# A change to a kernel

A Trainium2 kernel in raw Bass. Each change is traced through the code before it is run; then its result is given, and at the end why.

## The inputs

From the reference program:

~~~python
D_MODEL = 1024
BATCH = 1
SEQ = 256
DEPTH = 2
CHUNK = 64
N_META = 16
NORM_EPS = 1e-6
HEAD_DIM = 64
MIX_WIDTH = D_MODEL
ATTN_HEADS = MIX_WIDTH // 2 // HEAD_DIM
KV_HEADS = ATTN_HEADS // 4
Q_PER_KV = ATTN_HEADS // KV_HEADS
ATTN_Q = ATTN_HEADS * HEAD_DIM
ATTN_KV = KV_HEADS * HEAD_DIM
ATTN_COLS = ATTN_Q + 2 * ATTN_KV
WINDOW = 128
WINDOW_CHUNKS = WINDOW // CHUNK
RWKV_HEADS = MIX_WIDTH // 4 // HEAD_DIM
RWKV_W = RWKV_HEADS * HEAD_DIM
W_RANK = 64
A_RANK = 64
G_RANK = 128
RWKV_COLS = 3 * RWKV_W + W_RANK + A_RANK + G_RANK
GN_EPS = 64e-5
CONV_CH = MIX_WIDTH - ATTN_Q - RWKV_W
CONV_K = 31
CONV_COLS = 2 * CONV_CH
IN_COLS = ATTN_COLS + RWKV_COLS + CONV_COLS
PEER_HEADS = 8
N_KEYS = 128
N_EXPERTS = N_KEYS * N_KEYS
PEER_TOPK = 16
PEER_QDIM = 256
PEER_HALF = PEER_QDIM // 2
PEER_BLOCK = 256
kernel_name = "hymba_rwkv7_conformer_swa_peer_trunk"
_drawn_inputs = setup_inputs
def setup_inputs(seed: int = 0) -> dict:
    key = jax.random.key(seed)
    ks = iter(jax.random.split(key, 40))
    nrm = lambda shape, scale: jax.random.normal(next(ks), shape, jnp.float32) * scale
    return {
        "x": nrm((BATCH, SEQ, D_MODEL), 1.0),
        "meta": nrm((N_META, D_MODEL), 1.0),
        "norm1_g": 1.0 + nrm((DEPTH, D_MODEL), 0.02),
        "w_in": nrm((DEPTH, D_MODEL, IN_COLS), D_MODEL ** -0.5),
        "q_norm_g": 1.0 + nrm((DEPTH, HEAD_DIM), 0.02),
        "k_norm_g": 1.0 + nrm((DEPTH, HEAD_DIM), 0.02),
        "attn_sinks": nrm((DEPTH, ATTN_HEADS), 0.5),
        "rwkv_mu": 0.5 + nrm((DEPTH, RWKV_COLS), 0.2),
        "rwkv_w0": -1.0 + nrm((DEPTH, RWKV_W), 0.5),
        "rwkv_w_lora": nrm((DEPTH, W_RANK, RWKV_W), 0.1),
        "rwkv_a0": nrm((DEPTH, RWKV_W), 0.1),
        "rwkv_a_lora": nrm((DEPTH, A_RANK, RWKV_W), 0.5 * A_RANK ** -0.5),
        "rwkv_g_lora": nrm((DEPTH, G_RANK, RWKV_W), G_RANK ** -0.5),
        "rwkv_k_k": 0.85 + nrm((DEPTH, RWKV_W), 0.05),
        "rwkv_k_a": 1.0 + nrm((DEPTH, RWKV_W), 0.05),
        "rwkv_r_k": nrm((DEPTH, RWKV_HEADS, HEAD_DIM), 0.1),
        "rwkv_gn_g": 1.0 + nrm((DEPTH, RWKV_W), 0.02),
        "rwkv_gn_b": nrm((DEPTH, RWKV_W), 0.02),
        "conv_w": nrm((DEPTH, CONV_K, CONV_CH), CONV_K ** -0.5),
        "conv_b": nrm((DEPTH, CONV_CH), 0.02),
        "conv_ln_g": 1.0 + nrm((DEPTH, CONV_CH), 0.02),
        "conv_ln_b": nrm((DEPTH, CONV_CH), 0.02),
        "w_out": nrm((DEPTH, MIX_WIDTH, D_MODEL), 0.5 * MIX_WIDTH ** -0.5),
        "norm2_g": 1.0 + nrm((DEPTH, D_MODEL), 0.02),
        "peer_wq": nrm((DEPTH, D_MODEL, PEER_HEADS * PEER_QDIM), D_MODEL ** -0.5),
        "peer_keys": nrm((DEPTH, PEER_HEADS, 2, N_KEYS, PEER_HALF), PEER_HALF ** -0.5),
        "peer_u": nrm((DEPTH, N_EXPERTS, D_MODEL), D_MODEL ** -0.5),
        "peer_v": nrm((DEPTH, N_EXPERTS, D_MODEL), PEER_HEADS ** -0.5),
    }
def setup_inputs(seed=0):
    import zlib
    import numpy as np
    out = dict(_drawn_inputs(seed))
    spreads = {}
    factors = {'q_norm_g': 3.131,
     'k_norm_g': 3.554,
     'rwkv_k_k': 21.988,
     'rwkv_gn_b': 2.805,
     'conv_ln_b': 2.776,
     'attn_sinks': 64.0}
    for name, (base, spread) in spreads.items():
        noise = np.random.default_rng([zlib.crc32(name.encode()), seed]).standard_normal(out[name].shape)
        drawn = base * np.exp(spread * noise) if base else spread * noise
        out[name] = __import__('jax').numpy.asarray(drawn.astype(out[name].dtype))
    for name, factor in factors.items():
        out[name] = (out[name] * factor).astype(out[name].dtype)
    return out
~~~

## The kernel

This version passes the check below. Parts that the changes do not touch are left out, as marked.

~~~python
from contextlib import ExitStack
import numpy as np
import concourse.bass as bass
from concourse import mybir
ALU = mybir.AluOpType
ACT = mybir.ActivationFunctionType
AX = mybir.AxisListType
F32 = mybir.dt.float32
F32R = mybir.dt.float32r
U32 = mybir.dt.uint32
P = 128
D = 1024
DC = D // P
SEQ = 256
NMETA = 16
T = SEQ + NMETA
DEPTH = 2
HD = 64
NORM_EPS = 1e-6
GN_EPS = 64e-5
CHUNK = 64
ZR, ZCU, ZCG, ZQ, ZK, ZV = 0, 8, 10, 12, 16, 17
NZ = 18
NOUT = D // P
NCH = -(-T // CHUNK)
PAD = NCH * CHUNK - T
TP = NCH * CHUNK
LEVELS = (1, 2, 4, 8, 16, 32)
CONV_K = 31
CPAD = CONV_K - 1
AH = 8
PH = 8
NKEYS = 128
TOPK = 16
NQ = PH * 2
TILES = ((0, NMETA), (NMETA, P), (NMETA + P, P))
NT = len(TILES)
NEG = -3.0e38
FAR = 1.0e30
VEC = dict(norm1=(0, 8), norm2=(8, 8), qg=(16, 1), kg=(17, 1), mu=(18, 8), w0=(26, 2), a0=(28, 2), k_k=(30, 2),
           k_a=(32, 2), r_k=(34, 2), gn_g=(36, 2), gn_b=(38, 2), conv_b=(40, 2), ln_g=(42, 2), ln_b=(44, 2),
           conv_w=(46, 2 * CONV_K), sink=(46 + 2 * CONV_K, AH))
NVEC = 46 + 2 * CONV_K + AH
RES = dict(ident=(0, P), ones=(P, P), iota=(2 * P, P), norm_eps=(3 * P, 1), gn_eps=(3 * P + 1, 1))
NRES = 3 * P + 2
MIX = {}
NMIX = 0
# ... lines 48 to 51 left out
WR = 4
AHEAD = WR - 2
NPROJ = NZ + NOUT + NQ
NU0 = NPROJ
NV0 = NU0 + NKEYS
NW = NV0 + NKEYS
OHT = 4
class Layer:
    def __init__(self, l):
# ... lines 61 to 63 left out
        self.steps = self.nt // OHT
        self.split = NKEYS - self.steps
        self.quiet = 56 if not self.last else 40
        self.tiles = [x for x in TILES if x[0] >= self.t0]
        if 2 * self.nt <= 512:
            self.gate_banks = (0, 1)
            self.out_at = [[(4 + c // 2, (c % 2) * self.nt, 0, self.nt)] for c in range(DC)]
        else:
            self.gate_banks = (0, 0)
            self.out_at = [[(1 + c, 0, 0, self.nt)] for c in range(DC - 1)]
            rest = 512 - self.nt
            self.out_at.append([(1, self.nt, 0, rest), (2, self.nt, rest, self.nt - rest)])
        assert self.split % WR == 0 and self.quiet % WR == 0 and self.quiet <= self.split
LAYERS = [Layer(l) for l in range(DEPTH)]
G0 = [sum(2 * LAYERS[m].steps for m in range(l)) for l in range(DEPTH + 1)]
SC0 = [sum(4 * len(LAYERS[m].tiles) for m in range(l)) for l in range(DEPTH)]
A0 = [sum(2 * len(LAYERS[m].tiles) for m in range(l)) for l in range(DEPTH + 1)]
KEYS_OF = (NMETA, 144, 208)
V_TILES = (("z", 0, P, (0, 0)), ("z", P, 16, (0, 1)), ("vcat", 0, P, (1, 0)), ("vcat", P, 80, (1, 1)))
Q2_AT = [(1, 0, 0, T), (2, 0, 0, T), (7, 0, 0, T), (0, 0, 0, T), (1, T, 0, 512 - T), (2, T, 512 - T, 2 * T - 512)]
WARM = dict(prepare=48, gram=8, level=4, update=0, x=0, u=0, norm=30)
PE_STEPS = 7
SLOPES = [2.0 ** (-8.0 * (h + 1) / AH) for h in range(AH)]
def constants():
    res = np.zeros((P, NRES), np.float32)
    res[:, 0:P] = np.eye(P)
    res[:, P:2 * P] = 1.0
    res[:, 2 * P:3 * P] = np.arange(P)[None]
    res[:, 3 * P] = NORM_EPS
    res[:, 3 * P + 1] = GN_EPS
    mix = np.zeros((P, NMIX), np.float32)
    def put(name, a):
        a = np.asarray(a, np.float32)
        mix[:a.shape[0], MIX[name][0]:MIX[name][0] + MIX[name][1]] = a.reshape(a.shape[0], -1)
    p = np.arange(P)
    put("blk", p[:, None] // HD == p[None] // HD)
    s, t = np.arange(CHUNK)[:, None], np.arange(CHUNK)[None]
    both = lambda a: np.concatenate([a, a], 0)
    put("mask4", both(np.stack([s < t, s <= t, s < t, s <= t], 1)))
    put("id2", both(s == t))
    cross = lambda b, r, c: (r // (2 * b) == c // (2 * b)) & ((r // b) % 2 == 1) & ((c // b) % 2 == 0)
    put("negm1", both(-1.0 * cross(1, s, t)))
    put("negm1T", both(-1.0 * cross(1, t, s)))
    put("mT", np.stack([np.kron(np.eye(2), cross(b, t, s)) for b in LEVELS[1:]], 1))
    put("distM", np.abs(np.arange(NMETA)[:, None] - np.arange(NMETA)[None]))
    def dist(q0, keys):
        q = q0 + np.arange(P)[:, None]
        k = np.asarray(keys)[None]
        qc, kc = (q - NMETA) // CHUNK, (k - NMETA) // CHUNK
        ok = (k < NMETA) | ((kc <= qc) & (kc >= qc - 1))
        return np.where(ok, np.abs(q - k), FAR)
    put("distA", dist(NMETA, range(0, 144)))
    put("distB", dist(NMETA + P, list(range(16)) + list(range(80, 272))))
    return res, mix
class Link:
    def __init__(self, eng, sem):
        self.eng, self.sem, self.n = eng, sem, 0
    def __call__(self, ins):
        ins.then_inc(self.sem, 1)
        self.n = self.n + 1
        self.eng.wait_ge(self.sem, self.n)
class Arena:
    def __init__(self, tensor, start=0):
        self.t, self.at = tensor, start
    def take(self, n, parts=P):
        a = self.t[0:parts, self.at:self.at + n]
        self.at += n
        assert self.at <= self.t.shape[1], self.at
        return a
def splits(n):
    return [(a, min(P, n - a)) for a in range(0, n, P)]
def bc(ap, axis, n):
    a = ap.unsqueeze(axis)
    shape = list(a.shape)
    shape[axis] = n
    return a.broadcast_to(shape)
def trunk(nc, h0, vec, res_c, mix_c, lora_c, keys_c, w_c, u_c, v_c, out):
    with ExitStack() as ctx:
        def sb(name, cols, dt=F32, parts=P):
            return ctx.enter_context(nc.sbuf_tensor(name, [parts, cols], dt))
        def twice(raw, low, cols):
            with nc.sbuf_tensor(raw, [P, cols], F32) as a:
                pass
            return a, sb(low, cols, F32R)
        def sem(name):
            return ctx.enter_context(nc.semaphore(name))
# ... lines 150 to 161 left out
        ps = ctx.enter_context(nc.psum_tensor("ps", [P, 8, 512], F32))
# ... lines 163 to 175 left out
        def res(name):
            a, n = RES[name]
            return res_t[:, a:a + n]
        ident, ones, iota = res("ident"), res("ones"), res("iota")
        def vcol(l, name, i=0, parts=slice(0, P)):
            a = VEC[name][0] + i
            return vecs[parts, l, a:a + 1]
        A = Arena(arena_t)
# ... lines 184 to 191 left out
        def two(n=T):
            return A.take(2 * n).rearrange("p (j t) -> p j t", j=2)
# ... lines 194 to 204 left out
        B = Arena(cat_t, 4 * T)
# ... lines 206 to 216 left out
        def diag(a):
            return a.rearrange("p (j c t) -> p j c t", j=2, c=NCH)
        DIAG = 2 * NCH * P
# ... lines 220 to 224 left out
        A.at = matrices
        gram = A.take(NCH * 2 * 4 * CHUNK).rearrange("p (c j m t) -> p c j m t", c=NCH, j=2, m=4)
        cm_d, tt_d, xm_d = (diag(A.take(DIAG)) for _ in range(3))
        vkb = A.take(NCH * 3 * 2 * P).rearrange("p (c m j n) -> p c m j n", c=NCH, m=3, j=2)
# ... lines 229 to 236 left out
        Z = Arena(z_t)
# ... lines 238 to 259 left out
        def mix(name, parts=P):
            a, n = MIX[name]
            return mix_m[0:parts, a:a + n]
# ... lines 263 to 342 left out
        s_al = sem("act_link")
        def after(steps):
            next(steps, None)
        def groups(l):
            for i, (s, q) in enumerate((s, q) for s in range(NT) if TILES[s] in LAYERS[l].tiles for q in range(2)):
                yield A0[l] + i, s, q, KEYS_OF[s], kcat if s == 2 else qn[:, 4, :]
        block = ctx.enter_context(nc.Block())
        @block.sync
# ... lines 351 to 354 left out
            def load(l, n, src, it=0):
                slot = (l * NW + n) % WR
                if l or n >= WR:
                    sp.wait_ge(s_use, l * NW + n - WR + 1 + WR * it)
                sp.dma_start(wraw_t[:, slot * D:(slot + 1) * D], src).then_inc(s_w[slot], 16)
# ... lines 360 to 385 left out
            def low(l, n, it=0):
                at = (l * NW + n) % WR * D
                slot = slice(at, at + D)
                pool.wait_ge(s_hi, l * NW + n + 1 + WR * it)
                g.tensor_tensor(wlo_t[:, slot], wraw_t[:, slot], whi_t[:, slot].bitcast(F32),
                                ALU.subtract).then_inc(s_lo, 1)
            def lows(l, n0, n1):
                whole = (n1 - n0) // WR
                with pool.Fori(0, whole) as it:
                    for j in range(WR):
                        low(l, n0 + j, it)
                for n in range(n0 + whole * WR, n1):
                    low(l, n)
# ... lines 399 to 422 left out
        def _(act):
# ... lines 424 to 426 left out
            def asked():
                req[0] += 1
                act.wait_ge(s_ar, req[0])
            def root(a, pieces=None, scale=1.0, eps=0.0):
                for dst, src in pieces or ((a, a),):
                    ins = nc.scalar.activation(dst, src, ACT.Sqrt, scale=scale, bias=eps)
                return ins
            def rsqrt(a, pieces=None, scale=1.0, eps=0.0):
                for dst, src in pieces or ((a, a),):
                    ins = nc.scalar.activation(dst, src, ACT.Ln, scale=scale, bias=eps)
                link(ins)
                return nc.scalar.activation(a, a, ACT.Exp, scale=-0.5)
            def norm_scale(l, k):
                act.wait_ge(s_ss, 2 * l + k + 1)
                root(var, ((var, ps[:, 0, 0:T]),), 1.0 / D, res("norm_eps")).then_inc(s_rs, 1)
            def high(l, n, it=0):
                if n >= NW:
                    l, n = l + 1, n - NW
                if l == DEPTH:
                    return
                slot = (l * NW + n) % WR
                act.wait_ge(s_w[slot], 16 * it + 16 * ((l * NW + n) // WR + 1))
                if l or n >= WR:
                    act.wait_ge(s_use, l * NW + n - WR + 1 + WR * it)
                nc.scalar.copy(whi_t[:, slot * D:(slot + 1) * D],
                               wraw_t[:, slot * D:(slot + 1) * D]).then_inc(s_hi, 1)
            def x_high(l, k, src, t0=0):
                for c in range(DC):
                    if k == 1:
                        act.wait_ge(s_cat, l + 1)
                    else:
                        act.wait_ge(s_xn, (2 * l + k // 2) * DC + c + 1)
                    nc.scalar.copy(xh[:, c, t0:T], src[:, c, t0:T]).then_inc(s_xh, 1)
            def squares(l, k):
                if 2 * l + k:
                    act.wait_ge(s_hd, l) if k == 0 else act.wait_ge(s_ed, (l + 1) * NOUT)
                else:
                    act.wait_ge(s_h, 48)
                nc.scalar.activation(sq[:, :, :], h[:, :, :], ACT.Square).then_inc(s_sq, 1)
            def evacuate(l, n, dst, nt):
                high(l, n + AHEAD)
                act.wait_ge(s_use, l * NW + n + 1)
                nc.scalar.copy(dst, ps[:, 1 + n % 2, 0:nt]).then_inc(s_ea, 1)
            def blocks(dst, src):
                for q in range(2):
                    c = slice(q * HD, (q + 1) * HD)
                    ins = nc.scalar.activation(dst[..., c], src, ACT.Copy, scale=blk[:, q * HD:q * HD + 1])
                return ins
            def attention(l):
                yield
                act.wait_ge(s_q2s, l + 1)
                root(qn, [(qn[:, min(c, 4), t0:t0 + n], ps[:, bank, at:at + n])
                           for c, (bank, at, t0, n) in enumerate(Q2_AT)], 1.0 / HD,
                      res("norm_eps")).then_inc(s_qs, 1)
                for _ in range(6):
                    yield
                for n, s, q, nk, _ in groups(l):
                    q0, nq = TILES[s]
                    if q == 0:
                        yield
                        yield
                        act.wait_ge(s_te, n // 2 + 1)
                        pr = prob[0:nq, 0:AH * nk].rearrange("p (h k) -> p h k", h=AH)
                        for hh in range(AH):
                            nc.scalar.activation(pr[:, hh, :], pr[:, hh, :], ACT.Exp, bias=small[0:nq, 1, hh:hh + 1],
                                                 scale=HD ** -0.5, accum_out=small[0:nq, 2, hh:hh + 1])
                        nc.scalar.activation(small[0:nq, 3, :], small[0:nq, 3, :], ACT.Exp).then_inc(s_ted, 1)
                        yield
                        yield
                    yield
                    act.wait_ge(s_tp, n + 1)
                    if n:
                        act.wait_ge(s_to, n)
                    for b, (k0, kn) in enumerate(splits(nk)):
                        ins = nc.scalar.copy(pT[0:kn, b, :, 0:nq],
                                             ps[0:kn, 1 + b, :].rearrange("p (h n) -> p h n", h=4)[:, :, 0:nq])
                    ins.then_inc(s_tpc, 1)
                    yield
                    act.wait_ge(s_to, n + 1)
                    nc.scalar.copy(cat[q * HD:(q + 1) * HD, 0:4, q0:q0 + nq],
                                   ps[q * HD:(q + 1) * HD, 1, :].rearrange("p (h n) -> p h n",
                                                                           h=4)[:, :, 0:nq]).then_inc(s_toc, 1)
            for l in range(DEPTH):
                L = LAYERS[l]
                squares(l, 0)
                if l == 0:
                    for n in range(AHEAD):
                        high(0, n)
                norm_scale(l, 0)
# ... lines 516 to 546 left out
                for c in range(NCH):
                    act.wait_ge(s_tm, l * NCH + c + 1)
                    nc.scalar.copy(vkb[:, c, 0:2].rearrange("p m j n -> p (m j n)"), ps[:, 3 + 2 * (c % 2), :])
                    nc.scalar.copy(vkb[:, c, 2].rearrange("p j n -> p (j n)"),
                                   ps[:, 4 + 2 * (c % 2), 0:2 * P]).then_inc(s_tmc, 1)
                after(steps)
                after(steps)
                after(steps)
                act.wait_ge(s_grc, NCH * (l + 1))
                blocks(g0_d, gram[:, :, :, 0, :].rearrange("p c j t -> p j c t")).then_inc(s_g0, 1)
                for b in range(len(LEVELS) - 1):
                    for j in range(2):
                        act.wait_ge(s_x, 2 * (len(LEVELS) - 1) * l + 2 * b + j + 1)
                        src = ps[:, 3 + j, 0:NCH * CHUNK].rearrange("p (c t) -> p c t", c=NCH)
                        nc.scalar.copy(xm[:, j], src)
                        blocks(xm_d[:, j], src).then_inc(s_xc, 1)
                    after(steps)
                    after(steps)
                    after(steps)
                for c in range(NCH):
                    after(steps)
                    act.wait_ge(s_cy, NCH * l + c + 1)
                    nc.scalar.copy(yT[:, :, c * CHUNK:(c + 1) * CHUNK],
                                   ps[:, 6 + c % 2, 0:2 * CHUNK].rearrange("p (j t) -> p j t",
                                                                          j=2)).then_inc(s_yc, 1)
                    after(steps)
                act.wait_ge(s_pd, PE_STEPS * l + 4)
                root(t2[:, :, :], [(t2[:, j, :], ps[:, 3 + j, 0:T]) for j in range(2)], 1.0 / HD,
                      res("gn_eps")).then_inc(s_rs, 1)
                for _ in steps:
                    pass
                act.wait_ge(s_pd, PE_STEPS * l + 6)
                root(t3[:, 0, 0:T], ((t3[:, 0, 0:T], ps[:, 3, 0:T]),), 1.0 / (2 * P),
                      res("norm_eps")).then_inc(s_rs, 1)
                asked()
                nc.scalar.activation(t2[:, :, :], t1[:, :, :], ACT.Sigmoid).then_inc(s_ad, 1)
                act.wait_ge(s_toc, A0[l + 1])
# ... lines 584 to 599 left out
                def gelus(i0, i1):
                    with act.Fori(0, (i1 - i0) // WR) as it:
                        for j in range(WR):
                            high(l, NU0 + i0 + j + AHEAD, it)
                            act.wait_ge(s_use, l * NW + NU0 + i0 + j + 1 + WR * it)
                            nc.scalar.activation(hid[l][:, bass.ds(WR * it + (i0 + j), 1), :].squeeze(1),
                                                 ps[:, 1 + j % 2, 0:L.nt], ACT.Gelu_apprx_tanh).then_inc(s_gelu, 1)
# ... lines 607 to 612 left out
                def act_highs(i0, i1):
                    with act.Fori(0, (i1 - i0) // WR) as it:
                        for j in range(WR):
                            act.wait_ge(s_use, l * NW + NV0 + i0 + j - 1 + WR * it)
                            nc.scalar.copy(act_hi[:, j % 2, 0:L.nt],
                                           hid[l][:, bass.ds(WR * it + (i0 + j), 1), :].squeeze(1)).then_inc(s_ah, 1)
                            high(l, NV0 + i0 + j + AHEAD, it)
# ... lines 620 to 628 left out
        def _(pe):
            def mm(out_, lhsT, rhs, start, stop):
                return nc.tensor.matmul(out_, lhsT, rhs, start=start, stop=stop, skip_group_check=True)
            req = [0]
            def asked():
                req[0] += 1
                pe.wait_ge(s_pe, req[0])
            def warm(n, bank):
                for _ in range(n):
                    mm(ps[:, bank, 0:P], zero_t[:, :], zero_t[:, :], True, True)
            def square_sums(l, k):
                pe.wait_ge(s_sq, 2 * l + k + 1)
                for c in range(DC):
                    last = mm(ps[:, 0, 0:T], ones, sq[:, c, :], c == 0, c == DC - 1)
                last.then_inc(s_ss, 1)
            def tile(l, n, out_of, hi_of, lo_of, it=0, between=None):
                slot = (l * NW + n) % WR
                pe.wait_ge(s_lo, l * NW + n + 1 + WR * it)
                for c in range(DC):
                    if between and c == DC // 2:
                        between()
                    for o, w in out_of(c):
                        for k, (a, b) in enumerate(((whi, hi_of), (whi, lo_of), (wlo, hi_of))):
                            last = mm(o, a[:, slot, c, :], b(c, w), *flags(out_of, c, k))
                last.then_inc(s_use, 1)
            def flags(out_of, c, k):
                return (False, True) if out_of.keeps else (c == 0 and k == 0, c == DC - 1 and k == 2)
            def summed(bank, t0=0):
                def f(c):
                    return [(ps[:, bank, 0:T - t0], slice(t0, T))]
                f.keeps = False
                return f
            def project(l, n, t0=0, it=0):
                tile(l, n, summed(1 + n % 2, t0), lambda c, w: xh[:, c, w], lambda c, w: xl[:, c, w], it)
            def attention(l):
# ... lines 664 to 667 left out
                last.then_inc(s_q2s, 1)
                yield
                for _ in range(5):
                    yield
                pe.wait_ge(s_qk, l + 1)
                for s, (src, k0, nk, _) in enumerate(V_TILES):
                    a = z[:, ZV, 1 + k0:1 + k0 + nk] if src == "z" else vcat[:, k0:k0 + nk]
                    last = nc.tensor.transpose(ps[0:nk, 1 + s % 2, (s // 2) * P:(s // 2 + 1) * P], a, ident)
                last.then_inc(s_vk, 1)
                yield
                pe.wait_ge(s_vkc, l + 1)
                def scores(n, s, q, nk, kt):
                    r = slice(q * HD, (q + 1) * HD)
                    q0, nq = TILES[s]
                    for c in range(4):
                        last = mm(ps[0:nq, 1 + c // 2, (c % 2) * nk:(c % 2 + 1) * nk], qn[r, c, q0:q0 + nq],
                                  kt[r, 0:nk], True, True)
                    last.then_inc(s_ts, 1)
                for n, s, q, nk, kt in groups(l):
                    q0, nq = TILES[s]
                    if n > A0[l]:
                        pe.wait_ge(s_toc, n)
                    if q == 0:
                        scores(n, s, 0, nk, kt)
                        yield
                        pe.wait_ge(s_tsc, n + 1)
                        scores(n, s, 1, nk, kt)
                        yield
                        yield
                        yield
                        pe.wait_ge(s_tn, n // 2 + 1)
                    for b, (k0, kn) in enumerate(splits(nk)):
                        for c in range(4):
                            at = (4 * q + c) * nk + k0
                            last = nc.tensor.transpose(ps[0:kn, 1 + b, c * P:c * P + nq], prob[0:nq, at:at + kn],
                                                       ident[0:nq, 0:nq])
                    last.then_inc(s_tp, 1)
                    yield
                    pe.wait_ge(s_tpc, n + 1)
                    for c in range(4):
                        for b, (k0, kn) in enumerate(splits(nk)):
                            last = mm(ps[q * HD:(q + 1) * HD, 1, c * P:c * P + nq],
                                      vkey[0:kn, max(s, 1) - 1, b, q * HD:(q + 1) * HD], pT[0:kn, b, c, 0:nq],
                                      b == 0, k0 + kn == nk)
                    last.then_inc(s_to, 1)
                    yield
            def x_split(l, k):
                pe.wait_ge(s_xl, (3 * l + k + 1) * DC)
            for l in range(DEPTH):
# ... lines 717 to 720 left out
                square_sums(l, 0)
                warm(WARM["norm"], 3)
                x_split(l, 0)
                L = LAYERS[l]
                def proj_in(n):
                    if n >= 2:
                        pe.wait_ge(s_ea, l * (NZ + NQ) + n - 1)
                    project(l, n)
# ... lines 729 to 752 left out
                pe.wait_ge(s_ea, l * (NZ + NQ) + NZ)
                warm(WARM["prepare"], 1)
                asked()
                pe.wait_ge(s_dg, 3 * (l + 1))
                for c in range(NCH):
# ... lines 758 to 764 left out
                    last.then_inc(s_tm, 1)
                after(steps)
                pe.wait_ge(s_tmc, (l + 1) * NCH)
                for c in range(NCH):
                    if c >= 2:
                        pe.wait_ge(s_grc, l * NCH + c - 1)
                    w = slice(c * CHUNK, (c + 1) * CHUNK)
                    for j in range(2):
                        for m, a in enumerate((ka_d, be_d)):
                            mm(ps[:, 5 + c % 2, (j * 4 + 2 * m) * CHUNK:(j * 4 + 2 * m + 2) * CHUNK],
                               a[:, j, c, :], alrh[:, :, j, w], True, True)
                        last = mm(ps[:, 3 + j, c * CHUNK:(c + 1) * CHUNK], al_d[:, j, c, :], be[:, j, w], True, True)
                    last.then_inc(s_gram, 1)
                    if c >= 3:
                        after(steps)
                pe.wait_ge(s_qs, l + 1)
                warm(WARM["gram"], 7)
                nlev = len(LEVELS) - 1
                for b in range(nlev):
                    for j in range(2):
                        if b and not j:
                            warm(WARM["level"], 3)
                        pe.wait_ge(s_ti, 2 * nlev * l + 2 * b + j + 1)
                        for c in range(NCH):
                            last = mm(ps[:, 3 + j, c * CHUNK:(c + 1) * CHUNK], cm_d[:, j, c, :], ti[:, j, c, :],
                                      True, True)
                        last.then_inc(s_x, 1)
                    after(steps)
                    warm(WARM["update"], 7)
                    for j in range(2):
                        pe.wait_ge(s_xc, 2 * nlev * l + 2 * b + j + 1)
                        pe.wait_ge(s_tt, 2 * (nlev + 1) * l + 2 * b + j + 1)
                        if b < nlev - 1:
                            for c in range(NCH):
                                last = mm(ps[:, 5 + j, c * CHUNK:(c + 1) * CHUNK], tt_d[:, j, c, :], xm[:, j, c, :],
                                          True, True)
                            last.then_inc(s_up, 1)
                        for c in range(NCH):
                            last = mm(ps[:, 7 - 7 * j, c * CHUNK:(c + 1) * CHUNK], xm_d[:, j, c, :],
                                      tt_[:, j, c, :], True, True)
                        last.then_inc(s_up, 1)
                        after(steps)
                pe.wait_ge(s_tt, 2 * (nlev + 1) * (l + 1))
                pe.wait_ge(s_g0, l + 1)
                for c in range(NCH):
                    w = slice(c * CHUNK, (c + 1) * CHUNK)
                    k = NCH * l + c
                    jw = lambda j, n: slice(j * n, (j + 1) * n)
                    yb = 6 + c % 2
                    for j in range(2):
                        mm(ps[:, 3, jw(j, P)], g0_d[:, j, c, :], vtok[:, c, j, :], j == 0, False)
                    pe.wait_ge(s_st, k + 1)
                    for j in range(2):
                        last = mm(ps[:, 3, jw(j, P)], al_d[:, j, c, :], state[:, c % 2, j, :], False, True)
                    last.then_inc(s_cx, 1)
                    if c < NCH - 1:
                        for j in range(2):
                            mm(ps[:, 5, jw(j, P)], ktok[:, c, j, :], vtok[:, c, j, :], j == 0, False)
                    after(steps)
                    warm(WARM["x"], 4)
                    pe.wait_ge(s_xs, k + 1)
                    for j in range(2):
                        last = mm(ps[:, 4, jw(j, P)], tt_d[:, j, c, :], xs[:, j, :], True, True)
                    last.then_inc(s_cu, 1)
                    if c >= 2:
                        pe.wait_ge(s_yc, k - 1)
                    for j in range(2):
                        mm(ps[:, yb, jw(j, CHUNK)], state[:, c % 2, j, :], rh[:, j, w], j == 0, False)
                        mm(ps[:, yb, jw(j, CHUNK)], vtok[:, c, j, :], gram[:, c, j, 1, :], False, False)
                    warm(WARM["u"], 3)
                    pe.wait_ge(s_us, k + 1)
                    if c < NCH - 1:
                        for j in range(2):
                            last = mm(ps[:, 5, jw(j, P)], btok[:, c, j, :], us[:, j, :], False, True)
                        last.then_inc(s_cs, 1)
                    for j in range(2):
                        last = mm(ps[:, yb, jw(j, CHUNK)], us[:, j, :], gram[:, c, j, 3, :], False, True)
                    last.then_inc(s_cy, 1)
                    after(steps)
                for k in range(2):
                    if k:
# ... lines 846 to 854 left out
                for k in range(2):
# ... lines 856 to 858 left out
                    last.then_inc(s_pd, 1)
                warm(WARM["norm"], 0)
                x_split(l, 1)
                for m in range(NOUT):
# ... lines 863 to 868 left out
                square_sums(l, 1)
                warm(WARM["norm"], 3)
                x_split(l, 2)
                for m in range(NQ):
# ... lines 873 to 887 left out
                def hidden(i, it):
                    if not (isinstance(it, int) and i < 2):
                        pe.wait_ge(s_gelu, l * NKEYS + i - 1 + WR * it)
                    project(l, NU0 + i, L.t0, it)
                def spread(k, it, banks, n, first, every=WR):
                    pe.wait_ge(s_oh, G0[l] + k + 1 + every * it)
                    if not first:
                        pe.wait_ge(s_gm, G0[l] + k - (banks[0] != banks[1]) + every * it)
                    for t in range(OHT):
                        last = mm(ps[:, banks[k % 2], t * n:(t + 1) * n], ohB[:, k % 2, t, :],
                                  ohA[:, k % 2, t, 0:n], True, True)
                    last.then_inc(s_gp, 1)
# ... lines 900 to 921 left out
                def pieces(c):
                    return [(ps[:, bank, at:at + n], slice(t0, t0 + n)) for bank, at, t0, n in L.out_at[c]]
                pieces.keeps = True
                def output(i, it, between=None):
                    pe.wait_ge(s_act, l * NKEYS + i + 1 + WR * it)
                    tile(l, NV0 + i, pieces, lambda c, w: act_hi[:, i % 2, w], lambda c, w: act_lo[:, i % 2, w], it,
                         between)
# ... lines 929 to 945 left out
        def _(dve):
# ... lines 947 to 949 left out
            def ask_pe(ins):
                ins.then_inc(s_pe, 1)
                npe[0] += 1
            def ask_pe_and_wait(ins):
                ask_pe(ins)
                dve.wait_ge(s_pe, npe[0])
            def pe_done():
                npd[0] += 1
                dve.wait_ge(s_pd, npd[0])
            def act_done(n=1):
                nad[0] += n
                dve.wait_ge(s_ad, nad[0])
            nrs = [0]
            def scaled(a):
                nrs[0] += 1
                dve.wait_ge(s_rs, nrs[0])
                link(v.reciprocal(a, a))
            def x_low(l, k, src, dst, t0, c):
                dve.wait_ge(s_xh, (3 * l + k) * DC + c + 1)
                v.tensor_tensor(dst[:, c, t0:T], src[:, c, t0:T], xh[:, c, t0:T].bitcast(F32),
                                ALU.subtract).then_inc(s_xl, 1)
            def norm(l, k, t0=0):
                scaled(var)
                for c in range(DC):
                    v.scalar_tensor_tensor(xn[:, c, t0:T], h[:, c, t0:T], vcol(l, "norm2" if k else "norm1", c),
                                           var[:, t0:T], ALU.mult, ALU.mult).then_inc(s_xn, 1)
                    if c:
                        x_low(l, 2 * k, xn, xl, t0, c - 1)
                x_low(l, 2 * k, xn, xl, t0, DC - 1)
            def cms(j, b):
                return v.tensor_tensor(cm_d[:, j].rearrange("p c (q t) -> p c q t", q=2),
                                       bc(gram[:, :, j, 2, :], 2, 2),
                                       bc(mT[:, b].rearrange("p (q t) -> p q t", q=2), 1, NCH), ALU.mult)
            def tt_diag(j):
                v.tensor_tensor(tt_d[:, j].rearrange("p c (q t) -> p c q t", q=2), bc(tt_[:, j], 2, 2),
                                bc(blk.rearrange("p (q t) -> p q t", q=2), 1, NCH), ALU.mult).then_inc(s_tt, 1)
            def update(bank):
                return ps[:, bank, 0:NCH * CHUNK].rearrange("p (c t) -> p c t", c=NCH)
            def attention(l):
                L = LAYERS[l]
                yield
                yield
                yield
                dve.wait_ge(s_qs, l + 1)
                for c in range(0, 5, 2):
                    a = qn[:, c:min(c + 2, 5), :]
                    link(v.reciprocal(a, a))
                    yield
                for c in range(5):
                    link(v.scalar_tensor_tensor(qn[:, c, :], z[:, ZQ + c, 1:T + 1], vcol(l, "kg" if c == 4 else "qg"),
                                                qn[:, c, :], ALU.mult, ALU.mult))
                for src, dst in ((qn[:, 4, :], kcat), (z[:, ZV, 1:T + 1], vcat)):
                    link(v.tensor_copy(dst[:, 0:NMETA], src[:, 0:NMETA]))
                    ins = v.tensor_copy(dst[:, NMETA:208], src[:, 80:T])
                    link(ins) if dst is kcat else ins.then_inc(s_qk, 1)
                yield
                dve.wait_ge(s_vk, l + 1)
                for s, (src, k0, nk, (sl, b)) in enumerate(V_TILES):
                    ins = v.tensor_copy(vkey[0:nk, sl, b, :], ps[0:nk, 1 + s % 2, (s // 2) * P:(s // 2 + 1) * P])
                    link(ins) if s < len(V_TILES) - 1 else ins.then_inc(s_vkc, 1)
                for n, s, q, nk, _ in groups(l):
                    yield
                    if q:
                        yield
                        yield
                        continue
                    q0, nq = TILES[s]
                    dist = mix(("distM", "distA", "distB")[s], nq)
                    pr = prob[0:nq, 0:AH * nk].rearrange("p (h k) -> p h k", h=AH)
                    m_, nm, rs, es, rd = (small[0:nq, i, :] for i in range(5))
                    sink = vecs[0:nq, l, VEC["sink"][0]:VEC["sink"][0] + AH]
                    for qq in range(2):
                        dve.wait_ge(s_ts, n + qq + 1)
                        for c in range(4):
                            hh = 4 * qq + c
                            ins = v.scalar_tensor_tensor(pr[:, hh, :], dist, -SLOPES[hh] * HD ** 0.5,
# ... lines 1026 to 1028 left out
                        if qq == 0:
                            yield
                    dve.wait_ge(s_tsc, n + 2)
                    link(v.tensor_reduce(m_, pr, AX.X, ALU.max))
                    link(v.scalar_tensor_tensor(m_, m_, HD ** -0.5, sink, ALU.mult, ALU.max))
                    link(v.tensor_scalar(nm, m_, -1.0, None, ALU.mult))
                    v.tensor_tensor(es, sink, m_, ALU.subtract).then_inc(s_te, 1)
                    yield
                    yield
                    dve.wait_ge(s_ted, n // 2 + 1)
                    link(v.tensor_tensor(rs, rs, es, ALU.add))
                    link(v.reciprocal(rd, rs))
                    v.tensor_tensor(pr, pr, bc(rd, 2, nk), ALU.mult).then_inc(s_tn, 1)
                    yield
            for l in range(DEPTH):
                if l == 0:
                    dve.wait_ge(s_h, 48)
                L = LAYERS[l]
                norm(l, 0)
                dve.wait_ge(s_mix, 32 * (l + 1))
                link(v.memset(z[:, :, 0:1], 0.0))
# ... lines 1050 to 1106 left out
                nlev = len(LEVELS) - 1
                after(steps)
                for c in range(NCH):
                    dve.wait_ge(s_gram, NCH * l + c + 1)
                    v.tensor_tensor(gram[:, c].rearrange("p j m t -> p j (m t)"),
                                    ps[:, 5 + c % 2, :].rearrange("p (j m) -> p j m", j=2),
                                    bc(mask4, 1, 2), ALU.mult).then_inc(s_grc, 1)
                    if c >= 3:
                        after(steps)
                dve.wait_ge(s_grc, NCH * (l + 1))
                for j in range(2):
# ... lines 1118 to 1120 left out
                    cms(j, 0).then_inc(s_ti, 1)
                    link(v.tensor_tensor(tt_[:, j], gram[:, :, j, 2, :], bc(negm1T, 1, NCH), ALU.mult))
                    link(v.tensor_tensor(tt_[:, j], tt_[:, j], bc(id2, 1, NCH), ALU.add))
                    tt_diag(j)
                for b in range(nlev):
                    last = b == nlev - 1
                    for j in range(2):
                        if not last:
                            dve.wait_ge(s_x, 2 * nlev * l + 2 * b + j + 1)
                            link(cms(j, b + 1))
                    after(steps)
                    for j in range(2):
                        up = (2 * (2 * nlev - 1) * l + 4 * b + 2 * j) if not last else \
                            (2 * (2 * nlev - 1) * l + 4 * b + j - 1)
                        if not last:
                            dve.wait_ge(s_up, up + 1)
                            v.tensor_tensor(ti[:, j], ti[:, j], update(5 + j), ALU.subtract).then_inc(s_ti, 1)
                        dve.wait_ge(s_up, up + 2)
                        link(v.tensor_tensor(tt_[:, j], tt_[:, j], update(7 - 7 * j), ALU.subtract))
                        tt_diag(j)
                        after(steps)
                for c in range(NCH):
                    e = (c + 1) * CHUNK
                    k = NCH * l + c
                    flat = lambda a: a.rearrange("p j n -> p (j n)")
                    dve.wait_ge(s_st, k + 1)
                    if c < NCH - 1:
                        for j in range(2):
                            link(v.tensor_scalar(decayed[:, j, :], state[:, c % 2, j, :], dall[:, j, e - 1:e], None,
                                                 ALU.mult))
                    dve.wait_ge(s_cx, k + 1)
                    v.tensor_copy(flat(xs), ps[:, 3, 0:2 * P]).then_inc(s_xs, 1)
                    after(steps)
                    dve.wait_ge(s_cu, k + 1)
                    v.tensor_scalar(flat(us), ps[:, 4, 0:2 * P], -1.0, None, ALU.mult).then_inc(s_us, 1)
                    if c < NCH - 1:
                        dve.wait_ge(s_cs, (NCH - 1) * l + c + 1)
                        for j in range(2):
                            ins = v.scalar_tensor_tensor(state[:, (c + 1) % 2, j, :], ps[:, 5, j * P:(j + 1) * P],
                                                         dall[:, j, e - 1:e], decayed[:, j, :], ALU.mult, ALU.add)
                            link(ins) if j == 0 else ins.then_inc(s_st, 1)
                    after(steps)
                pe_done()
                for j in range(2):
                    link(v.scalar_tensor_tensor(t1[:, j, :], ps[:, 3 + j, 0:T], -1.0 / HD, yT[:, j, PAD:TP],
                                                ALU.mult, ALU.add))
                ask_pe(v.tensor_tensor(t2[:, :, :], t1[:, :, :], t1[:, :, :], ALU.mult))
# ... lines 1168 to 1197 left out
                dve.wait_ge(s_ed, (l + 1) * NOUT)
                norm(l, 1, L.t0)
                for s, (t0, nt) in enumerate(L.tiles):
                    dve.wait_ge(s_sc, SC0[l] + 4 * s + 4)
                    hs = [(hh, p) for hh in range(PH) for p in range(2)]
                    score = lambda hh, p: sc[0:nt, s, 2 * hh + p, :]
                    def top16(items, val, idx, src):
                        def each(f):
                            for it_ in items[:-1]:
                                f(*it_).then_inc(s_dl, 1)
                                link.n += 1
                            link(f(*items[-1]))
                        each(lambda *a: v.max(val(*a)[:, 0:8], src(*a)))
                        each(lambda *a: v.max_index(idx(*a)[:, 0:8], val(*a)[:, 0:8], src(*a)))
                        each(lambda *a: v.match_replace(src(*a), val(*a)[:, 0:8], src(*a), NEG))
                        each(lambda *a: v.max(val(*a)[:, 8:16], src(*a)))
                        each(lambda *a: v.max_index(idx(*a)[:, 8:16], val(*a)[:, 8:16], src(*a)))
# ... lines 1215 to 1249 left out
                def onehots(k, part, it, every, first):
                    i0, n = (0, L.split) if part == 0 else (L.split, NKEYS - L.split)
                    b = k % 2
                    t0 = OHT * every * it + (L.t0 + OHT * (k - part * L.steps))
                    if not first:
                        dve.wait_ge(s_gp, G0[l] + k - 1 + every * it)
                    v.tensor_tensor(ohB[:, b], bc(iota, 1, OHT), bc(sel[:, 2, bass.ds(t0, OHT)], 2, P),
# ... lines 1257 to 1262 left out
                def apply(k, part, it, every, banks):
                    i0, n = (0, L.split) if part == 0 else (L.split, NKEYS - L.split)
                    t0 = OHT * every * it + OHT * (k - part * L.steps)
                    dve.wait_ge(s_gp, G0[l] + k + 1 + every * it)
                    hv = hid[l][:, i0:i0 + n, bass.ds(t0, OHT)]
                    v.tensor_tensor(hv, hv, ps[:, banks[k % 2], 0:OHT * n].rearrange("p (t i) -> p i t", t=OHT),
                                    ALU.mult).then_inc(s_gm, 1)
                def act_low(i, it):
                    dve.wait_ge(s_ah, l * NKEYS + i + 1 + WR * it)
                    v.tensor_tensor(act_lo[:, i % 2, 0:L.nt], hid[l][:, bass.ds(WR * it + i, 1), :].squeeze(1),
                                    act_hi[:, i % 2, 0:L.nt].bitcast(F32), ALU.subtract).then_inc(s_act, 1)
# ... lines 1274 to 1292 left out
                def gate(k, it, every, i=None):
                    onehots(k, 1, it, every, False)
                    if i is not None:
                        act_low(i, it)
                    apply(k, 1, it, every, L.gate_banks)
# ... lines 1298 to 1321 left out
                for c in range(DC):
                    for bank, at, t0, n in L.out_at[c]:
                        hc = h[:, c, L.t0 + t0:L.t0 + t0 + n]
                        ins = v.tensor_tensor(hc, hc, ps[:, bank, at:at + n], ALU.add)
                        ins.then_inc(s_hd, 1) if c == DC - 1 and t0 + n == L.nt else link(ins)
                dve.wait_ge(s_hd, l + 1)
def weight_tiles(w):
    n = w.shape[1] // P
    return w.reshape(DC, P, n, P).transpose(2, 1, 0, 3).reshape(n, P, D)
def lay_out(a):
# ... lines 1332 to 1342 left out
    for l in range(DEPTH):
        def put(name, value):
            at, n = VEC[name]
            vec[:, l, at:at + n] = value
# ... lines 1347 to 1361 left out
        keys.append(f["peer_keys"][l].reshape(NQ, NKEYS, P).transpose(2, 0, 1).reshape(P, NQ * NKEYS))
    return dict(h0=h0, vec=vec.reshape(P, DEPTH * NVEC), res_c=res, mix_c=mix,
                lora_c=lora.reshape(DEPTH, P, 4 * P), keys_c=np.stack(keys), w_c=np.stack(w), u_c=np.stack(u),
                v_c=f["peer_v"].reshape(DEPTH, NKEYS, P, D))
def kernel(**inputs):
    import concourse.bacc as bacc
    from concourse.bass_utils import run_bass_kernel_spmd
    arrays = {k: np.ascontiguousarray(a) for k, a in lay_out(inputs).items()}
    nc = bacc.Bacc("TRN2", target_bir_lowering=False, num_devices=1)
    aps = {k: nc.dram_tensor(k, a.shape, mybir.dt.from_np(a.dtype), kind="ExternalInput").ap()
           for k, a in arrays.items()}
    out = nc.dram_tensor("out", (P, DC, SEQ), F32, kind="ExternalOutput").ap()
    trunk(nc, out=out, **aps)
    got = run_bass_kernel_spmd(nc, [arrays], core_ids=[0]).results[0]["out"]
    return got.transpose(2, 1, 0).reshape(1, SEQ, D)
~~~

## The check

Each version is built for the chip and then run in the instruction-level simulator with its race detector on. The run must end, and the outputs must be finite and agree with the reference within bounds. A version can fail by a data race, a semaphore race, a deadlock, NaN or inf, wrong values, a read of memory that it has not written, or a refusal by the build. The simulator fills memory that was never written with NaN and refuses most reads of bytes that still belong to an earlier tile.

## Change 1, to the kernel above

~~~diff
--- before.py
+++ after.py
@@ -81,7 +81,7 @@
 KEYS_OF = (NMETA, 144, 208)
 V_TILES = (("z", 0, P, (0, 0)), ("z", P, 16, (0, 1)), ("vcat", 0, P, (1, 0)), ("vcat", P, 80, (1, 1)))
 Q2_AT = [(1, 0, 0, T), (2, 0, 0, T), (7, 0, 0, T), (0, 0, 0, T), (1, T, 0, 512 - T), (2, T, 512 - T, 2 * T - 512)]
-WARM = dict(prepare=48, gram=8, level=4, update=0, x=0, u=0, norm=30)
+WARM = dict(prepare=48, norm=30)
 PE_STEPS = 7
 SLOPES = [2.0 ** (-8.0 * (h + 1) / AH) for h in range(AH)]
 def constants():
@@ -491,8 +491,8 @@
                             nc.scalar.activation(pr[:, hh, :], pr[:, hh, :], ACT.Exp, bias=small[0:nq, 1, hh:hh + 1],
                                                  scale=HD ** -0.5, accum_out=small[0:nq, 2, hh:hh + 1])
                         nc.scalar.activation(small[0:nq, 3, :], small[0:nq, 3, :], ACT.Exp).then_inc(s_ted, 1)
-                        yield
-                        yield
+                        for _ in range(3):
+                            yield
                     yield
                     act.wait_ge(s_tp, n + 1)
                     if n:
@@ -501,6 +501,7 @@
                         ins = nc.scalar.copy(pT[0:kn, b, :, 0:nq],
                                              ps[0:kn, 1 + b, :].rearrange("p (h n) -> p h n", h=4)[:, :, 0:nq])
                     ins.then_inc(s_tpc, 1)
+                    yield
                     yield
                     act.wait_ge(s_to, n + 1)
                     nc.scalar.copy(cat[q * HD:(q + 1) * HD, 0:4, q0:q0 + nq],
@@ -560,10 +561,10 @@
                         src = ps[:, 3 + j, 0:NCH * CHUNK].rearrange("p (c t) -> p c t", c=NCH)
                         nc.scalar.copy(xm[:, j], src)
                         blocks(xm_d[:, j], src).then_inc(s_xc, 1)
+                    for _ in range(5):
+                        after(steps)
+                for c in range(NCH):
                     after(steps)
-                    after(steps)
-                    after(steps)
-                for c in range(NCH):
                     after(steps)
                     act.wait_ge(s_cy, NCH * l + c + 1)
                     nc.scalar.copy(yT[:, :, c * CHUNK:(c + 1) * CHUNK],
@@ -692,9 +693,8 @@
                         yield
                         pe.wait_ge(s_tsc, n + 1)
                         scores(n, s, 1, nk, kt)
-                        yield
-                        yield
-                        yield
+                        for _ in range(4):
+                            yield
                         pe.wait_ge(s_tn, n // 2 + 1)
                     for b, (k0, kn) in enumerate(splits(nk)):
                         for c in range(4):
@@ -702,6 +702,7 @@
                             last = nc.tensor.transpose(ps[0:kn, 1 + b, c * P:c * P + nq], prob[0:nq, at:at + kn],
                                                        ident[0:nq, 0:nq])
                     last.then_inc(s_tp, 1)
+                    yield
                     yield
                     pe.wait_ge(s_tpc, n + 1)
                     for c in range(4):
@@ -778,19 +779,15 @@
                     if c >= 3:
                         after(steps)
                 pe.wait_ge(s_qs, l + 1)
-                warm(WARM["gram"], 7)
                 nlev = len(LEVELS) - 1
                 for b in range(nlev):
                     for j in range(2):
-                        if b and not j:
-                            warm(WARM["level"], 3)
                         pe.wait_ge(s_ti, 2 * nlev * l + 2 * b + j + 1)
                         for c in range(NCH):
                             last = mm(ps[:, 3 + j, c * CHUNK:(c + 1) * CHUNK], cm_d[:, j, c, :], ti[:, j, c, :],
                                       True, True)
                         last.then_inc(s_x, 1)
                     after(steps)
-                    warm(WARM["update"], 7)
                     for j in range(2):
                         pe.wait_ge(s_xc, 2 * nlev * l + 2 * b + j + 1)
                         pe.wait_ge(s_tt, 2 * (nlev + 1) * l + 2 * b + j + 1)
@@ -799,6 +796,7 @@
                                 last = mm(ps[:, 5 + j, c * CHUNK:(c + 1) * CHUNK], tt_d[:, j, c, :], xm[:, j, c, :],
                                           True, True)
                             last.then_inc(s_up, 1)
+                        after(steps)
                         for c in range(NCH):
                             last = mm(ps[:, 7 - 7 * j, c * CHUNK:(c + 1) * CHUNK], xm_d[:, j, c, :],
                                       tt_[:, j, c, :], True, True)
@@ -821,7 +819,6 @@
                         for j in range(2):
                             mm(ps[:, 5, jw(j, P)], ktok[:, c, j, :], vtok[:, c, j, :], j == 0, False)
                     after(steps)
-                    warm(WARM["x"], 4)
                     pe.wait_ge(s_xs, k + 1)
                     for j in range(2):
                         last = mm(ps[:, 4, jw(j, P)], tt_d[:, j, c, :], xs[:, j, :], True, True)
@@ -831,7 +828,7 @@
                     for j in range(2):
                         mm(ps[:, yb, jw(j, CHUNK)], state[:, c % 2, j, :], rh[:, j, w], j == 0, False)
                         mm(ps[:, yb, jw(j, CHUNK)], vtok[:, c, j, :], gram[:, c, j, 1, :], False, False)
-                    warm(WARM["u"], 3)
+                    after(steps)
                     pe.wait_ge(s_us, k + 1)
                     if c < NCH - 1:
                         for j in range(2):
@@ -1010,8 +1007,8 @@
                 for n, s, q, nk, _ in groups(l):
                     yield
                     if q:
-                        yield
-                        yield
+                        for _ in range(5):
+                            yield
                         continue
                     q0, nq = TILES[s]
                     dist = mix(("distM", "distA", "distB")[s], nq)
@@ -1135,6 +1132,7 @@
                         if not last:
                             dve.wait_ge(s_up, up + 1)
                             v.tensor_tensor(ti[:, j], ti[:, j], update(5 + j), ALU.subtract).then_inc(s_ti, 1)
+                        after(steps)
                         dve.wait_ge(s_up, up + 2)
                         link(v.tensor_tensor(tt_[:, j], tt_[:, j], update(7 - 7 * j), ALU.subtract))
                         tt_diag(j)
@@ -1153,6 +1151,7 @@
                     after(steps)
                     dve.wait_ge(s_cu, k + 1)
                     v.tensor_scalar(flat(us), ps[:, 4, 0:2 * P], -1.0, None, ALU.mult).then_inc(s_us, 1)
+                    after(steps)
                     if c < NCH - 1:
                         dve.wait_ge(s_cs, (NCH - 1) * l + c + 1)
                         for j in range(2):
~~~

### Trace

1. The hunks, in order.
   - `WARM` keeps only `prepare` and `norm`.
   - ACT attention: the two yields after the `s_ted` increment become three, and one more yield stands between `s_tpc` and the `s_to` wait.
   - ACT main: five `after(steps)` per level instead of three. Each chunk has two before the `s_cy` wait and one after it, where it had one and one.
   - PE attention: three yields after the second `scores` become four, and one more follows `s_tp`.
   - PE main: the warm matmuls on banks 7, 3, 7, 4 and 3 go. One `after` per `j` is added before the bank 7/0 matmuls, and one replaces `warm(WARM["u"], 3)`.
   - DVE attention: a `q == 1` group takes five yields instead of two. DVE main: one `after` per `j` before the `up + 2` wait, and one after `s_us`.

2. Are the removed names still used, or did any wait leave with the warms? The printed remaining uses are `WARM["prepare"]` and `WARM["norm"]`. No `wait_ge` is deleted; `pe.wait_ge(s_qs, l + 1)` stays. Lines left out could name other keys, but none printed does.

3. Did a warm matmul prepare PSUM bits or zeros? Level matmuls into banks 3/4, 5/6 and 7/0 use `True, True`. Chunk bank 3 starts with `j == 0` in `g0_d`, bank 5 with `j == 0` in `ktok`, bank `yb` with `j == 0` in `state`, and bank 4 uses `True, True`. By the Trainium skill's PSUM page, a start matmul clears the bits of its bank, and later ones overwrite clear columns. Here `j == 1` lands on disjoint columns, so nothing depended on the warms.

4. Slot counts. `NCH` = 5. Each engine prints three slots before the levels: PE one plus c = 3, 4; ACT three; DVE one plus two. Five levels give 25 and five chunks give 15, total 43 on each engine. Any extra slot in left-out lines is not known. Call the slots P, A and D. Level b has slots 4+5b to 8+5b; chunk c has 29+3c to 31+3c.

5. Generator periods, new.
   - PE: P7 `s_vk`, P8 first scores, P9 second, P10 to P12 empty, P13 `s_tp`, P14 empty, P15 `s_to`, P16 `s_tp`, P17 empty, P18 `s_to`, P19 next tile: 11. The left-out start of PE attention is taken to hold no yield.
   - ACT: A2 `s_qs`, A10 `s_ted`, A14 `s_tpc`, A16 `s_toc`, A17 `s_tpc`, A19 `s_toc`, A21 next `s_ted`: 11.
   - DVE: D4 waits `s_qs`, D7 `s_qk`, D8 `s_vkc`, D9 and D10 scores, D12 `s_tn`, D13 to D19 empty, D20 next: 11.

   The three stay in step.

6. Does a level deadlock with the steps inside it? With s = 3+5b, DVE slot s+2 follows `up + 1`, which PE issues after slot s+1, and slot s+3 follows `up + 2`, issued after P(s+2). So D(m) needs only P(m-1). ACT slots of a level need both `s_x`, issued before P(s+1). PE's next `s_ti` for j = 1 comes after D(s+3) and before D(s+4), and its `s_xc` needs only earlier ACT slots.

7. First tile by hand. P7 waits D7, which needs P6. D8 waits P7; P8 waits D8; D9 waits P8; P9 waits D9; D10 waits P9; A10 waits D10; D12 waits A10. P13 waits D12. A14, first slot of level 2, waits P13, and its main-line `s_x` precedes P14. P15 waits A14; A16 waits P15; P16 waits A16; A17 waits P16; P18 waits A17; A19 waits P18; P19 waits A19. A19 sits after level 3's `s_x`, issued before P19. No cycle.

8. Second tile. D20 waits P19; P20 waits D20; A21 waits D21; D23 waits A21; P24 waits D23. Before P24, `s_ti` for level 4 needs D up to slot 21. A25 waits P24; P26 waits A25; A27 waits P26; P27 waits A27; A28 waits P27; P29 waits A28. In level 4 DVE skips `up + 1`, and its counts are 17 and 18, matching PE's 2·9 increments per layer. No cycle.

9. Third tile meets the chunks. In chunk 0, P29 follows `s_cx`, P30 follows `s_cu`, P31 follows `s_cy`.
   - A30 waits P29 and stands before ACT's `s_cy` wait; P30 waits A30. Would a single `after` there have blocked? The new second one puts A30 ahead of that wait, so it closes.
   - D31 waits P30 and needs `s_cs`, issued before P31. P31 waits D31. D32 waits P31; A32 waits D32, and A31 needs only chunk 0's `s_cy`.
   - D34 waits A32; P35 waits D34. D34's `s_cs` is issued before P34. A36 (chunk 2, before its `s_cy`) waits P35; P37 waits A36.
   - A38 waits P37; P38 waits A38; A39 waits P38; P40 waits A39; A41 waits P40. A40 needs chunk 3's `s_cy`, issued before P40.

   PE's `s_yc` wait at c = 2 wants chunk 0's copy, ahead of A31. All is closed within 43 slots.

10. Layer 1 has fewer tiles if `t0` excludes the meta rows; the pattern then ends earlier, and `next(steps, None)` is harmless after the end. First groups skip `s_toc` through `n > A0[l]`.

11. Could the new interleaving race on banks? Attention groups touch banks 1 and 2 only; levels and chunks touch 0 and 3 to 7. Q2's banks 0 and 7 are released by `s_qs`, which PE waits for before the levels. Inside attention, `s_qk`, `s_vkc`, `s_tsc`, `s_tn`, `s_tpc` and `s_toc` order each reuse, and `pT` waits `s_to`.

12. Could SBUF race? DVE's new slot after `us` is followed by the `s_cs` wait, except in the last chunk; `s_us` is incremented by the instruction itself, and `link` counts remain sequential. The arena placement of `prob`, `kcat` and `vkey` is left out. `kcat` is now written in level 0 rather than level 1, but no printed line shows a buffer live only in between.

13. The forecast is a pass. The riskiest new placement is A30 against P30 in chunk 0, closed by the second `after(steps)` ahead of `act.wait_ge(s_cy, ...)`. Unseen arena overlap and unseen slot counts are the remaining doubt.

Verdict before the run: it passes the check (chance of passing: 90 in 100).

### Result

The version passed the check.

## Why change 1 passed

A near version deadlocked:

~~~text
DeadlockException: Deadlock detected!
simulate(): machine quiescent with 62 timeline(s) still parked — deadlock:
  core 0 I-1075: parked on SemWait { wait: SyncWait { sync_type: semaphore, id: 146, ant_name: Some("chunk_y_in_psum"), wait_mode: sem_ge_imm, wait_value: Some(1), wait_reg: None }, receive_overhead_ns: 8 }
  core 0 I-11125: parked on SemWait { wait: SyncWait { sync_type: semaphore, id: 110, ant_name: Some("weight_tile_used"), wait_mode: sem_ge_reg, wait_value: None, wait_reg: Some("SP_tmp_88") }, receive_overhead_ns: 0 }
[cut]
~~~

From that version to this one:

~~~diff
--- before.py
+++ after.py
@@ -566,9 +566,9 @@
                 for c in range(NCH):
                     after(steps)
+                    after(steps)
                     act.wait_ge(s_cy, NCH * l + c + 1)
                     nc.scalar.copy(yT[:, :, c * CHUNK:(c + 1) * CHUNK],
                                    ps[:, 6 + c % 2, 0:2 * CHUNK].rearrange("p (j t) -> p j t",
                                                                           j=2)).then_inc(s_yc, 1)
-                    after(steps)
                     after(steps)
                 act.wait_ge(s_pd, PE_STEPS * l + 4)
~~~

Each engine steps its own attention generator between waits of the recurrence, so a slot that blocks also holds that engine's main line. The code decides this.

The tightest place is chunk 0. The printed slots before the chunks are 3 + 5·5 = 28. On PE, slot 29 follows `s_cx`. Slot 30 is the new `after(steps)` ahead of `pe.wait_ge(s_us, k + 1)`, so it precedes `s_cy`. Slot 30 opens the third tile with `pe.wait_ge(s_toc, n)`, n = 4. ACT makes the fourth `s_toc` increment in its own slot 30. The second `after(steps)` before `act.wait_ge(s_cy, NCH * l + c + 1)` puts that slot ahead of the wait.

In the near version only slot 29 stood there. ACT then waited for `s_cy`, PE for `s_toc`, for ever. The message fits: I-1075 is parked on `chunk_y_in_psum` at 1, the value for l = 0, c = 0. The part of it shown does not include PE's wait, so that partner is likely; `weight_tile_used` is likely downstream.

The original kernel also had a single slot before `s_cy`. There the attention period was 8 and 18 printed slots came before the chunks, so PE's third tile opened in slot 24, the second slot of chunk 2, after `s_cy`.

On a chip. No chip run of this version is shown, and a pass in the simulator leaves that open.

The trace in hindsight. The forecast was right. Step 9 decided it: it asks whether a single `after` would have blocked and closes that with "The new second one puts A30 ahead of that wait", the very difference from the near version. Recounting confirms period 11 on all three engines, 28 slots before the chunks, 43 in total, and A30 against P30. Step 5 guessed that the left-out start of PE attention holds no yield, and step 4 relied on printed slots alone; the near version's stop at value 1 agrees with both counts. Step 7's D9-to-P9 order rests on the left-out `s_tsc` increment. Step 10 supposed which tiles layer 1 keeps, and step 12 left the arena placement open; the pass settles these only for the simulator.

To carry over. When slots of interleaved generators are moved among semaphore waits, number the slots per engine and check that each slot another engine waits for stands before any main-line wait that depends on what that engine does after waiting for the slot.
